# A change to a kernel

A Trainium2 kernel in Tile. Each change is traced through the code before it is run; then its result is given, and at the end why.

## The inputs

From the reference program:

~~~python
D_MODEL = 1024
BATCH = 1
SEQ = 1024
DEPTH = 2
DEC_BATCH = 8
DEC_SEQ = 4
PAST_LEN = 256
PAGE_SIZE = 128
N_EVEN = (DEPTH + 1) // 2
N_ODD = DEPTH // 2
D_A = D_MODEL // 2
N_BLK_A = 8
CONV_W = 4
RG_C = 8.0
DH_B = 64
H_B = (D_MODEL // 2) // DH_B
W_B = H_B * DH_B
DIL_PATTERNS = ((128, 1), (512, 4), (2048, 16))
WIN_MAX = 2048
DH_C = 64
H_C = (D_MODEL // 2) // (2 * DH_C)
W_C = H_C * 2 * DH_C
DK_D = 128
DV_D = 128
H_D = (D_MODEL // 2) // DV_D
W_DK = H_D * DK_D
W_D = H_D * DV_D
CHUNK_D = 16
N_BUCKETS = 32
T5_MAX_DIST = 2048
N_BIAS = H_B
Q_BLK = 128
IN_AB = 2 * D_A + 4 * W_B
OUT_AB = D_A + W_B
IN_CD = 4 * W_C + 2 * W_DK + 2 * W_D
OUT_CD = W_C + W_D
EPS = 1e-6
NEG = -1e30
kernel_name = 'hawk_longnet_diff_hgrn2_hybrid_step'
~~~

The reference program's inputs, by name, type and shape:

~~~text
x_prompt: float32 [1, 1024, 1024]
x_sample: float32 [8, 4, 1024]
state_conv_a: float32 [1, 8, 3, 512]
state_h_a: float32 [1, 8, 512]
cache_win_k: float32 [1, 8, 256, 8, 64]
cache_win_v: float32 [1, 8, 256, 8, 64]
cache_k_c: float32 [1, 20, 128, 4, 128]
cache_v_c: float32 [1, 20, 128, 4, 128]
state_s_d: float32 [1, 8, 4, 128, 128]
page_table: int32 [8, 2]
norm_g: float32 [2, 1024]
norm_final: float32 [1024]
rel_bias: float32 [32, 8]
w_in_ab: float32 [1, 1024, 3072]
conv_w_a: float32 [1, 4, 512]
conv_b_a: float32 [1, 512]
w_r_a: float32 [1, 8, 64, 64]
b_r_a: float32 [1, 8, 64]
w_i_a: float32 [1, 8, 64, 64]
b_i_a: float32 [1, 8, 64]
lam_a: float32 [1, 512]
w_out_ab: float32 [1, 1024, 1024]
w_in_cd: float32 [1, 1024, 4096]
lam_c: float32 [1, 4, 64]
subln_c: float32 [1, 128]
lb_d: float32 [2, 512]
gnorm_d: float32 [1, 128]
w_out_cd: float32 [1, 1024, 1024]
~~~

## The kernel

This version passes the check below. Parts that the changes do not touch are left out, as marked.

~~~python
import math
from contextlib import ExitStack
import numpy as np
import concourse.bass as bass
import concourse.tile as tile
from concourse import mybir
F32 = mybir.dt.float32
F32R = mybir.dt.float32r
I32 = mybir.dt.int32
U32 = mybir.dt.uint32
AF = mybir.ActivationFunctionType
ALU = mybir.AluOpType
PSUM = bass.MemoryType.PSUM
DRAM = bass.MemoryType.DRAM
P = 128
D = 1024
KC = D // P
SEQ = 1024
NB = 8
TS = 4
NS = NB * TS
NT = SEQ + NS
PAST = 256
CUT = 640
BLKS = ((0, 256), (256, 384), (640, 416))
TT = [(128 * i, 128) for i in range(8)] + [(SEQ, NS)]
NEG = -1e30
EPS = 1e-6
LAM_INIT = 0.8 - 0.6 * math.exp(-0.3)
LL = 1152
# ... lines 31 to 42 left out
def _constants():
    f = np.float32
    delta = 1023 - np.arange(LL)
    oh = np.zeros((32, LL), f)
    oh[_bucket(delta), np.arange(LL)] = 1
    cnt = (delta <= 128).astype(int) + ((delta % 4 == 0) & (delta <= 512)) + ((delta % 16 == 0) & (delta <= 2048))
    cnt = np.where(delta >= 0, cnt, 0)
    lb = np.where(cnt > 0, np.log(np.maximum(cnt, 1)), NEG).astype(f)
    lc = np.where(delta >= 0, 0, NEG).astype(f)
    line = np.ascontiguousarray(np.broadcast_to(np.stack([lb, lc])[None], (8, 2, LL)).astype(f))
# ... lines 53 to 68 left out
    csel = np.zeros((P, 2), f)
# ... lines 70 to 81 left out
class Trunk:
    def __init__(self, tc, I, O):
        self.tc, self.nc, self.I, self.O = tc, tc.nc, I, O
        self.n = 0
        self.ph = ""
        self.early = {}
# ... lines 88 to 94 left out
    def T(self, pool, shape, dt, tag, **kw):
        return pool.tile(shape, dt, tag=tag, name=self.nm(tag), **kw)
    def setup(self):
        nc, I = self.nc, self.I
        cp = self.cp
        T = self.T
        self.ident = T(cp, [P, P], F32, "ident")
# ... lines 102 to 105 left out
        self.eps = T(cp, [P, 1], F32, "eps")
        nc.vector.memset(self.eps, EPS)
    def setup_a_load(self, sp):
        nc, I, T, cp = self.nc, self.I, self.T, self.cp
        self.flip = T(cp, [P, P], F32, "flip")
        nc.sync.dma_start(self.flip, I["c_flip"])
        if True:
            rows = T(sp, [46, P], F32, "rows")
            r = 0
            pos = {}
            def load(name, ap, n):
                nonlocal r
                nc.sync.dma_start(rows[r:r + n, :], ap)
                pos[name] = r
                r += n
            load("conv_w", I["conv_w_a"].rearrange("o t (j p) -> (o t j) p", p=P), 16)
            load("conv_b", I["conv_b_a"].rearrange("o (j p) -> (o j) p", p=P), 4)
            load("b_r", I["b_r_a"].rearrange("o (j a) d -> (o j) (a d)", a=2), 4)
            load("b_i", I["b_i_a"].rearrange("o (j a) d -> (o j) (a d)", a=2), 4)
            load("lam", I["lam_a"].rearrange("o (j p) -> (o j) p", p=P), 4)
            load("lb", I["lb_d"].rearrange("o (j p) -> (o j) p", p=P), 8)
            load("subln", I["subln_c"], 1)
            load("gnorm", I["gnorm_d"], 1)
            self.pos = pos
            st_rows = T(sp, [32, 512], F32, "st_rows")
# ... lines 131 to 202 stand in the diff
        nc.sync.dma_start(oh, I["c_oh"])
# ... lines 204 to 219 stand in the diff
        return self.tpsum() if self.ph == "a" and self.npj % 2 else self.T(self.ps_p, [P, 512], F32, "pj")
    def tpsum(self):
        return self.T(self.ps_t, [P, 512], F32, "tp")
    def line_ap(self, m, off, dims):
        ln = self.lines[m][0]
        return bass.AP(ln.tensor, ln.offset + off, dims)
    def rms(self, pool, ss, log):
# ... lines 227 to 236 stand in the diff
        eng.tensor_scalar(v, ss, 1.0 / D, EPS, ALU.mult, ALU.add)
        yield o
        if log:
            nc.scalar.activation(u, v, AF.Ln)
            yield o
            nc.scalar.activation(r, u, AF.Exp, scale=-0.5)
            yield o
        else:
            nc.scalar.activation(u, v, AF.Sqrt)
            nc.vector.reciprocal(r, u)
        eng.tensor_tensor(u, r, r, ALU.mult)
        yield o
        if eng is nc.gpsimd:
            eng.tensor_tensor(u, u, v, ALU.mult)
            yield o
            eng.tensor_scalar(u, u, -0.5, 1.5, ALU.mult, ALU.add)
            yield o
            eng.tensor_tensor(o, u, r, ALU.mult)
            yield o
            return
        nc.vector.scalar_tensor_tensor(u, u, -0.5, v, ALU.mult, ALU.mult)
        yield o
        nc.vector.scalar_tensor_tensor(o, u, 1.5, r, ALU.add, ALU.mult)
        yield o
    def norm_rows(self, pool, x, rows, g, out):
        nc = self.nc
        ss = self.T(pool, [P, 1], F32, "nss")[:rows]
# ... lines 264 to 266 left out
    def norm_last(self, pool, x, g, out, store):
        nc = self.nc
        halves = slice(0, D // 2), slice(D // 2, D)
        ss = self.T(pool, [P, 2], F32, "nss2")
# ... lines 271 to 293 left out
    def to_xt(self, xn, rows, t0, pools=None):
# ... lines 295 to 304 left out
    def gain(self, pool, ap_row, tag):
        g = self.T(pool, [P, D], F32, tag)
        self.nc.sync.dma_start(g, bass.AP(ap_row.tensor, ap_row.offset, [[0, P], [1, D]]))
        return g
# ... lines 309 to 322 left out
    def spend(self, engine, cost, after=0.0):
# ... lines 324 to 326 left out
        self.ops, self.late, self.units = {}, [], 0.0
# ... lines 328 to 331 left out
        for _ in self.projection(*jobs):
            pass
    def projection(self, *jobs):
# ... lines 335 to 340 left out
        for t0, n in BLKS:
            for (hi, lo), (_, _, evac) in zip(ws, jobs):
                ps = self.pj()
                xh_, xl_ = self.xt(t0, n)
                for k in range(KC):
                    xh, xl = xh_[:, k], xl_[:, k]
# ... lines 347 to 378 left out
    def later(self, dt, f, key=None):
        self.late.append((self.clk["pe"] + dt, f, key))
        self.late.sort(key=lambda x: x[0])
# ... lines 382 to 395 left out
    def qkv(self, w, cols, outs, j, split):
        nc, T = self.nc, self.T
# ... lines 398 to 401 left out
        V = T(self.ap_, [P, 8, split, 2, P // split], F32R, "V")
# ... lines 403 to 418 left out
        Q = []
# ... lines 420 to 461 left out
        self.ops[j] = (Q, Kh, Kl, V, ready)
    def qk_pair(self, w, cols, outs, j, V):
        nc, T = self.nc, self.T
        cv, cq, ck = cols
        (kp, ks_), _ = outs
        Q, K = (T(self.ap_, [P, 2, SEQ], F32R, x) for x in ("Q2", "K2"))
# ... lines 468 to 494 left out
        self.ops[j] = (Q, K, V, ready)
# ... lines 496 to 500 left out
        nc, T = self.nc, self.T
        nk = P * (qb + 1)
        st = T(self.ap_, [P, 6], F32, "sst")
# ... lines 504 to 523 left out
    def score_steps(self, j, bts, qb, prs):
        nc, T = self.nc, self.T
        nk = P * (qb + 1)
        box = []
        def segment(s):
            Q, K, _, _ = self.ops[j]
# ... lines 530 to 568 left out
        nc, T = self.nc, self.T
        pt = self.tpsum()
# ... lines 571 to 577 left out
        ph = T(self.ap_, [P, 512], F32R, "PH")
# ... lines 579 to 586 left out
        nc, T = self.nc, self.T
# ... lines 588 to 616 left out
        nc, T = self.nc, self.T
# ... lines 618 to 667 left out
        rows, held = [0.0] * len(order), {}
# ... lines 669 to 716 left out
        for _ in fill:
            pass
    def sample_attn(self, m, load_k, load_v, is_c):
        nc, T, tc = self.nc, self.T, self.tc
        sp = self.sp
# ... lines 722 to 742 left out
        bs, bn, pr = sc1[:, 2688:2944], sc1[:, 2944:3008].rearrange("p (g s) -> p g s", g=2), sc1[:, 3008:3296]
        wx, per, most = (16, 4, 2048) if is_c else (32, 2, 1536)
        rows = 2 * wx
        def at(g, f, b):
# ... lines 747 to 749 left out
        left = most + 8 * rows
# ... lines 751 to 759 left out
        for g in range(2):
            sc = T(self.ps_s, [P, 512], F32, "sc")
# ... lines 762 to 825 left out
        for g in range(2):
# ... lines 827 to 832 left out
            for b4 in range(4):
# ... lines 834 to 836 left out
                before = rows * (b4 % per)
                ob = banks[b4 // per][:before + rows]
                for hf in range(2):
                    for v in parts(vr[:, hf]):
                        o = at(g, hf, b4)
                        nc.tensor.matmul(ob, sc2[:, o - before:o + rows], v, start=False, stop=(hf == 1),
                                         skip_group_check=True)
                    yield
            out = T(self.ps_v, [P, 512], F32, "pv")
            ev = T(self.wp, [P, 2, 512], F32, "wraw")
            for q, ob in enumerate(banks):
                nc.scalar.copy(ev[:, q], ob)
# ... lines 849 to 855 left out
                    r = slice(64 * a, 64 * a + 64)
                    nc.vector.tensor_copy(self.ys[r, :, 16 * g:16 * g + 16].rearrange("p j (q x) -> p j q x", q=2),
                                          out[r, :128].rearrange("p (q j a x) -> p j q a x", q=2, j=4, a=2)[:, :, :, a])
    def jobs_a(self, j, w):
        nc = self.nc
        XP = SEQ + 3 + NB * 7
        xp = self.T(self.tp_, [P, XP], F32, "xp")
        xs = xp[:, SEQ + 3:].rearrange("p (b r) -> p b r", b=NB)
        def evac(ps, t0, n):
            m = min(n, SEQ - t0)
# ... lines 866 to 872 stand in the diff
        pc, pos = self.pc, self.pos
        nc.gpsimd.memset(xp[:, 0:3], 0.0)
        nc.gpsimd.tensor_copy(xs[:, :, 0:3], self.stA[:, j, 0:24].rearrange("p (b r) -> p b r", b=NB))
        cs = self.cs[:, j]
        nc.gpsimd.tensor_copy(cs[:, 0:3], xp[:, SEQ:SEQ + 3])
        nc.gpsimd.tensor_copy(cs[:, 3:27].rearrange("p (b r) -> p b r", b=NB), xs[:, :, 4:7])
        xc = T(pool, [P, NT], F32, "xc")
        cw = [pc[:, pos["conv_w"] + 4 * t + j:pos["conv_w"] + 4 * t + j + 1] for t in range(4)]
        cb = pc[:, pos["conv_b"] + j:pos["conv_b"] + j + 1]
        xcs = xc[:, SEQ:].rearrange("p (b t) -> p b t", b=NB)
        for o, i in ((xc[:, :SEQ], lambda t: xp[:, t:t + SEQ]), (xcs, lambda t: xs[:, :, t:t + 4])):
            nc.vector.tensor_scalar(o, i(0), cw[0], cb, ALU.mult, ALU.add)
            for t in range(1, 4):
                nc.vector.scalar_tensor_tensor(o, i(t), cw[t], o, ALU.mult, ALU.add)
        return xc
    def mixer_a(self, j, bw, xc):
        nc, T, pool = self.nc, self.T, self.tq_
        pc, pos = self.pc, self.pos
        cs = self.cs[:, j]
        gt = []
        for which, bname in ((0, "b_r"), (1, "b_i")):
            g = T(pool, [P, NT], F32, f"gate{which}")
            for t0, n in BLKS:
                ps = T(self.ps_s, [P, 512], F32, "sc")
                nc.tensor.matmul(ps[:, :n], bw[:, which, j], xc[:, t0:t0 + n], start=True, stop=True)
                nc.scalar.activation(g[:, t0:t0 + n], ps[:, :n], AF.Sigmoid, bias=pc[:, pos[bname] + j:pos[bname] + j + 1])
# ... lines 899 to 903 left out
        nc.scalar.activation(aa, r, AF.Exp, scale=self.sp8[:, 1, j:j + 1])
# ... lines 905 to 925 left out
    def gate(self, w, c0, pool, tag, tanh):
        g, job = self.gate_job(w, c0, pool, tag, tanh)
        self.project(job)
        return g
    def gate_job(self, w, c0, pool, tag, tanh):
        nc = self.nc
        g = self.T(pool, [P, NT], F32, tag)
        def evac(ps, t0, n):
            o = g[:, t0:t0 + n]
            if tanh:
                nc.scalar.activation(o, ps, AF.Tanh, scale=0.5)
                nc.vector.scalar_tensor_tensor(o, o, 1.0, ps, ALU.add, ALU.mult)
            else:
                nc.scalar.activation(o, ps, AF.Sigmoid)
                nc.vector.tensor_tensor(o, o, ps, ALU.mult)
        return g, (w, c0, evac)
# ... lines 942 to 950 left out
    def operands(self, early, halves, i):
        nc = self.nc
        t0, rows = TT[i]
# ... lines 954 to 961 left out
        def space():
            return early.tile([P, 4, P], F32, tag="yin", name=self.nm("yin"), bufs=2)[:, :, :rows]
# ... lines 964 to 966 left out
        def rest():
# ... lines 968 to 974 left out
    def out_proj(self, early, pool, ws, halves, resid, sink, steps, new_xt, first):
        nc, T = self.nc, self.T
        order = list(range(KC)) if halves[0] is not None else [4, 5, 6, 7, 0, 1, 2, 3]
        for i in (0, 1, 2, 3, 4, 5, 6, 8, 7):
# ... lines 979 to 988 left out
            if i:
                yh, yl, rest = self.operands(early, halves, i)
            else:
                yh, yl, rest = first
# ... lines 993 to 1014 left out
        nc, T = self.nc, self.T
# ... lines 1016 to 1028 left out
        nc, T = self.nc, self.T
        sq = T(pool, [P, NT], F32, "hsq")
# ... lines 1031 to 1038 left out
        made = [split(*b) for b in BLKS[:ahead]]
# ... lines 1040 to 1048 left out
        nc.scalar.activation(sq, sq, AF.Exp, scale=-0.5)
        nc.vector.scalar_tensor_tensor(o, o, self.gnh, sq, ALU.mult, ALU.mult)
    def head_norm_sample(self, o, gcol, pool):
        nc, T = self.nc, self.T
        sq = T(pool, [P, 4, NS], F32, "shn")
        flat = sq.rearrange("p j x -> p (j x)")
        nc.scalar.activation(sq, o, AF.Square)
        ps = T(self.ps_s, [P, 512], F32, "sc")
# ... lines 1057 to 1061 left out
        nc, T, pool = self.nc, self.T, self.tp_
# ... lines 1063 to 1071 left out
        V = T(pool, [P, 9, P], F32, "VD")
# ... lines 1073 to 1094 left out
        self.ops[j] = q, qa, kk, V, tot, ready
# ... lines 1096 to 1114 left out
    def mixer_d(self, j, y):
        nc, T, pool = self.nc, self.T, self.tp_
        CH = 8
        qs = 0.5 * 128 ** -0.5
        q, qa, kk, V, tot, ready = self.ops[j]
        att = T(pool, [P, CH, P], F32, "att")
        atS = T(pool, [NS, NS], F32, "atS")
        at = [ready[0] + 1.2]
# ... lines 1123 to 1200 left out
        for g in range(2):
            acc = None
            for i in range(4):
# ... lines 1204 to 1221 left out
                S = S2
# ... lines 1223 to 1272 left out
        for _ in fill:
            pass
    def run(self, ctx):
        nc, tc, T, I, O = self.nc, self.tc, self.T, self.I, self.O
        self.cp = ctx.enter_context(tc.tile_pool(name="const", bufs=1))
        self.dp = ctx.enter_context(tc.tile_pool(name="scratch", bufs=1, space=DRAM))
        self.ps_p = ctx.enter_context(tc.tile_pool(name="ps_p", bufs=2, space=PSUM))
        self.ps_s = ctx.enter_context(tc.tile_pool(name="ps_s", bufs=3, space=PSUM))
        self.ps_t = ctx.enter_context(tc.tile_pool(name="ps_t", bufs=2, space=PSUM))
        self.ps_v = ctx.enter_context(tc.tile_pool(name="ps_v", bufs=1, space=PSUM))
        self.xp = ctx.enter_context(tc.tile_pool(name="xt", bufs=1))
        self.X = {}
        for part in range(2):
            self.new_xt(part)
        wp = ctx.enter_context(tc.tile_pool(name="w", bufs=2))
        class Weights:
            def tile(s, shape, dt, tag, name):
                return wp.tile(shape, dt, tag=tag, name=name, bufs=3 if tag == "wraw" else 2)
        self.wp = Weights()
        x1d = T(self.dp, [NT, D], F32, "x1d")
        yd = [T(self.dp, [4, P, NT], F32, f"yd{i}") for i in range(2)]
        def xrow(i):
            t0, rows = TT[i]
            return I["x_prompt"][0, t0:t0 + rows] if i < 8 else I["x_sample"].rearrange("b t d -> (b t) d")
        self.ph = "n"
        self.grow = T(self.wp, [P, D], F32, "wraw")[0:1]
        nc.scalar.dma_start(self.grow, I["norm_g"][0:1, :])
        nc.scalar.preload_act_table_set("natural_log_exp_and_others")
        stA = ExitStack()
        self.yp = stA.enter_context(tc.tile_pool(name="tAy", bufs=2))
        self.tp_ = stA.enter_context(tc.tile_pool(name="tAx", bufs=2))
# ... lines 1304 to 1310 stand in the diff
            nc.scalar.dma_start(x1d[t0:t0 + rows], x1[:rows])
            self.to_xt(xn, rows, t0)
        with ExitStack() as st:
            sample = self.phase_b(st)
            self.ph = "o"
            self.finish_layer(I["w_out_ab"][0], (yd[0], None), I["norm_g"][1], xrow, sink0, sample, None, True)
        self.phase_d(yd[1])
        def sink1(i, t0, rows, x2, xn, c=slice(0, D)):
            nc.sync.dma_start(O["y_p"][t0:t0 + rows, c] if i < 8 else O["y_s"], xn[:rows])
        with ExitStack() as st:
            sample = self.phase_c(st)
            self.ph = "p"
            self.finish_layer(I["w_out_cd"][0], (None, yd[1]), I["norm_final"],
                              lambda i: x1d[TT[i][0]:TT[i][0] + TT[i][1]], sink1, sample, self.sublnS, False)
    def normed(self, pool, xrow, jobs):
        nc, T, I = self.nc, self.T, self.I
        w, early = I["w_in_ab"][0], {}
        ss = T(pool, [P, 9], F32, "ss")
        nc.gpsimd.memset(ss, 1.0)
        ops, at = [], {}
        lat = 0.15
        rank = 0
        def op(name, engine, cost, deps, f):
# ... lines 1334 to 1353 stand in the diff
        load_x(3)
        load_w(1)
# ... lines 1356 to 1361 stand in the diff
        def square(i):
            sq = self.T(pool, [P, D], F32, "sq", bufs=1)
            nc.scalar.activation(sq[:TT[i][1]], xs[i][:TT[i][1]], AF.Square, accum_out=ss[:TT[i][1], i:i + 1])
        g = [T(self.ps_v, [P, 512], F32, "pv"), T(self.ps_s, [P, 512], F32, "sc")]
        def gain(h):
            nc.tensor.matmul(g[h], self.ones[0:1, :], self.grow[:, 512 * h:512 * h + 512], start=True, stop=True)
        idle = T(self.ps_s, [P, 512], F32, "sc")
# ... lines 1369 to 1391 stand in the diff
                    rt[i] = o[:, i - i0:i - i0 + 1]
            e = small[0]
# ... lines 1394 to 1407 stand in the diff
                        vals[i, h] = pt.rearrange("p (i t) -> p i t", i=4)[:, :, :rows]
                    def high(i=i, h=h, t0=t0, rows=rows):
                        nc.scalar.copy(self.xt(t0, rows)[0][:, 4 * h:4 * h + 4, :], vals[i, h])
                    def low(i=i, h=h, t0=t0, rows=rows):
# ... lines 1412 to 1427 stand in the diff
            for jb, (_, _, evac) in enumerate(jobs):
                bank = []
                for k in range(KC):
                    def products(k=k, jb=jb, t0=t0, m=m, bank=bank):
                        if k == 0:
                            bank.append(T(self.ps_p, [P, 512], F32, "pj")[:, :m])
                        hi, lo = early[jb]
                        xh, xl = (x[:, k] for x in self.xt(t0, m))
# ... lines 1436 to 1461 stand in the diff
    def finish_layer(self, w_out, halves, gain, resid, sink, sample, norm, new_xt):
        with ExitStack() as ph:
            o1 = ph.enter_context(self.tc.tile_pool(reuse_waits="tile", name=self.nm("o"), bufs=1))
            op = ph.enter_context(self.tc.tile_pool(reuse_waits="tile", name=self.nm("o"), bufs=1))
            o2 = ph.enter_context(self.tc.tile_pool(reuse_waits="tile", name=self.nm("ob"), bufs=2))
            ws = {}
            for k in range(KC):
                kk = k if halves[0] is not None else (k + 4) % KC
                ws[kk] = self.out_weight(o1 if k < 5 else op, w_out, kk, k > 3 or k % 2)
                if k == 4:
                    first = self.operands(op, halves, 0)
            steps = self.sample_part(o2, sample, norm)
            g = self.gain(op, gain, "gain")
            def done(i, t0, rows, x1):
                xn = self.T(op, [P, D], F32, "xn")
                if i == 7 and not new_xt:
                    return self.norm_last(o2, x1, g, xn, lambda c: sink(i, t0, rows, x1[:, c], xn[:, c], c))
                self.norm_rows(o2, x1, rows, g, xn)
                sink(i, t0, rows, x1, xn)
            self.out_proj(op, o2, ws, halves, resid, done, steps, new_xt, first)
    def phase_a(self, yd, ph, first):
        nc, tc, T, I, O = self.nc, self.tc, self.T, self.I, self.O
        self.ph = "a"
        w = I["w_in_ab"][0]
        if True:
            self.tq_ = ph.enter_context(tc.tile_pool(name="tA", bufs=2))
            one = ph.enter_context(tc.tile_pool(name="tA1", bufs=1))
            bw = T(one, [P, 2, 4, P], F32, "bw")
# ... lines 1490 to 1493 left out
                    nc.sync.dma_start(bw[64 * a:64 * a + 64, which, :, 64 * a:64 * a + 64], wv[a])
            self.cs = T(self.cp, [P, 4, 36], F32, "cs")
            chunks = [first]
            xc = self.conv_a(0, *first[2:4])
            sp = ph.enter_context(tc.tile_pool(name="setup2", bufs=1))
            with tc.manual_schedule(engines={mybir.EngineType.PE}):
                for j in range(4):
                    if j < 3:
                        chunks.append(self.jobs_a(j + 1, w))
                        self.project(chunks[j + 1][0])
# ... lines 1504 to 1512 stand in the diff
                    nc.gpsimd.tensor_tensor(y, y, chunks[j][4], ALU.mult)
                    nc.sync.dma_start(yd[j], y)
    def ends_a(self):
        nc, O, T = self.nc, self.O, self.T
        pt = T(self.ps_s, [P, 512], F32, "sc")
        for j in range(4):
            nc.tensor.transpose(pt[:36, P * j:P * j + P], self.cs[:, j], self.ident)
        rows = T(self.ap_, [P, 512], F32, "kst")[:36]
        nc.scalar.copy(rows, pt[:36])
        nc.sync.dma_start(O["conv_a_p"], rows[0:3])
# ... lines 1523 to 1525 left out
    def open_attention(self, st):
        self.sm = st.enter_context(self.tc.tile_pool(name=self.nm("y"), bufs=1))
        self.Y = self.T(self.sm, [P, 2, SEQ], F32, "Y")
        self.ys = self.T(self.sm, [P, 4, NS], F32, "ys")
        self.yraw, self.yb = (self.T(self.dp, [2, P, SEQ], F32, f"{self.ph}y{i}") for i in range(2))
    def attention(self, m, w, cq, ck, cv, cg, kname, vname, split, groups, norm):
        nc, T, O = self.nc, self.T, self.O
        y = self.Y
        with ExitStack() as ph:
# ... lines 1535 to 1544 left out
            early = ph.enter_context(self.tc.tile_pool(name=self.nm("at"), bufs=2))
            outer = ph.enter_context(self.tc.tile_pool(name=self.nm("at"), bufs=2))
            late = ph.enter_context(self.tc.tile_pool(name=self.nm("at"), bufs=2))
            bufs = {"Q2": 3 - m, "K2": 2, "Kh": 3, "Kl": 2, "Pr": 1 + m, "t32": 3 - m, "P0": 1, "P1": 1, "sst": 8, "pvt": 1, "hn": 1, "kst": 2}
# ... lines 1549 to 1557 left out
            def fill():
                for j in range(1, 4):
                    yield from proj(j)
                for j in range(4):
                    g, job = self.gate_job(w, cg + P * j, self.ap_, "t32", True)
# ... lines 1563 to 1582 left out
            def after(j):
# ... lines 1584 to 1589 left out
                def half(i):
# ... lines 1591 to 1594 left out
                    def rest():
# ... lines 1596 to 1625 left out
        self.sp = pool
# ... lines 1627 to 1632 left out
        nc, tc, T, I, O = self.nc, self.tc, self.T, self.I, self.O
        self.ph = "b"
# ... lines 1635 to 1642 left out
        nc, tc, T, I, O = self.nc, self.tc, self.T, self.I, self.O
        self.ph = "c"
# ... lines 1645 to 1654 left out
            def load(b, t):
                for hf in range(2):
                    i = 2 * b + hf
                    nc.gpsimd.indirect_dma_start(t[:, hf], None, src, bass.IndirectOffsetOnAxis(ap=idx[:, i:i + 1], axis=0))
# ... lines 1659 to 1662 left out
        nc, tc, T, I, O = self.nc, self.tc, self.T, self.I, self.O
        self.ph = "d"
# ... lines 1665 to 1693 left out
                def evac(ps, t0, n):
                    g = T(self.tp_, [P, 416], F32, "g")[:, :n]
                    nc.scalar.activation(g, ps, AF.Tanh, scale=0.5)
                    nc.vector.scalar_tensor_tensor(g, g, 1.0, ps, ALU.add, ALU.mult)
                    nc.vector.tensor_tensor(y[:, j, t0:t0 + n], y[:, j, t0:t0 + n], g, ALU.mult)
# ... lines 1699 to 1716 left out
def build(nc, inputs):
    arrays, I, O = {}, {}, {}
    for name, a in list(inputs.items()) + list(_constants().items()):
        a = np.ascontiguousarray(a)
        arrays[f"in_{name}_dram"] = a
        I[name] = nc.dram_tensor(f"in_{name}_dram", a.shape, mybir.dt.from_np(a.dtype), kind="ExternalInput").ap()
# ... lines 1723 to 1735 left out
~~~

## The check

Each version is built for the chip and then run in the instruction-level simulator with its race detector on. The run must end, and the outputs must be finite and agree with the reference within bounds. A version can fail by a data race, a semaphore race, a deadlock, NaN or inf, wrong values, a read of memory that it has not written, or a refusal by the build. The simulator fills memory that was never written with NaN and refuses most reads of bytes that still belong to an earlier tile. Tile gives a tile its slot at its first write; tiles of one tag take their slots in the order in which the code first writes them, while other ready work may be reordered; a deadlock over slots is found when the kernel is built.

## Change 1, to the kernel above

~~~diff
--- before.py
+++ after.py
@@ -131,72 +131,78 @@
             nc.sync.dma_start(st_rows[0:24], I["state_conv_a"].rearrange("o b r c -> (o b r) c"))
             nc.sync.dma_start(st_rows[24:32], I["state_h_a"].rearrange("o b c -> (o b) c"))
             self.rows, self.st_rows = rows, st_rows
-    def setup_a(self):
-        nc, I, T, cp = self.nc, self.I, self.T, self.cp
+            self.lc = T(sp, [P, 4, 64], F32, "lc")
+            nc.sync.dma_start(self.lc, bass.AP(I["lam_c"].tensor, 0, [[0, P], [64, 4], [1, 64]]))
+            self.csel = T(sp, [P, 2], F32, "csel")
+            nc.sync.dma_start(self.csel, I["c_csel"])
+    def setup_a(self, sp, idle):
+        nc, T, cp = self.nc, self.T, self.cp
         pos, rows, st_rows, r = self.pos, self.rows, self.st_rows, 42
-        with ExitStack() as st:
-            sp = st.enter_context(self.tc.tile_pool(name="setup", bufs=1))
-            self.pc = T(cp, [P, 46], F32, "pc")
-            pt = self.tpsum()
-            nc.tensor.transpose(pt[:, :r], rows[:r], self.ident[:r, :r])
-            nc.vector.tensor_copy(self.pc[:, :r], pt[:, :r])
-            self.stA = T(cp, [P, 4, 32], F32, "stA")
-            pt = self.tpsum()
-            for j in range(4):
-                nc.tensor.transpose(pt[:, 32 * j:32 * j + 32], st_rows[:, P * j:P * j + P], self.ident[:32, :32])
-            nc.vector.tensor_copy(self.stA.rearrange("p j c -> p (j c)"), pt[:, :128])
-            lam = self.pc[:, pos["lam"]:pos["lam"] + 4]
-            w = T(sp, [P, 8, 4], F32, "w")
-            nc.vector.tensor_scalar(w[:, 0], lam, -1.0, 0.0, ALU.mult, ALU.max)
-            nc.vector.tensor_scalar(w[:, 1], lam, -1.0, None, ALU.mult)
-            nc.vector.tensor_tensor(w[:, 1], w[:, 1], lam, ALU.min)
-            nc.scalar.activation(w[:, 2], w[:, 1], AF.Exp)
-            nc.vector.tensor_scalar(w[:, 3], w[:, 2], 1.0, None, ALU.add)
-            nc.scalar.activation(w[:, 4], w[:, 3], AF.Ln)
-            nc.vector.tensor_scalar(w[:, 5], w[:, 3], -1.0, 1e-30, ALU.add, ALU.max)
-            nc.vector.reciprocal(w[:, 6], w[:, 5])
-            nc.vector.tensor_tensor(w[:, 4], w[:, 4], w[:, 6], ALU.mult)
-            nc.vector.tensor_scalar(w[:, 7], w[:, 3], 1.0, None, ALU.is_equal)
-            nc.vector.tensor_tensor(w[:, 4], w[:, 4], w[:, 7], ALU.max)
-            nc.vector.tensor_tensor(w[:, 2], w[:, 2], w[:, 4], ALU.mult)
-            self.sp8 = T(cp, [P, 2, 4], F32, "sp8")
-            nc.vector.tensor_tensor(w[:, 0], w[:, 0], w[:, 2], ALU.add)
-            nc.vector.tensor_scalar(self.sp8[:, 0], w[:, 0], 8.0, None, ALU.mult)
-            nc.vector.tensor_scalar(self.sp8[:, 1], w[:, 0], -8.0, None, ALU.mult)
-    def setup_b(self, sp):
-        nc, I, T, cp, pos = self.nc, self.I, self.T, self.cp, self.pos
-        lb0 = self.pc[:, pos["lb"]:pos["lb"] + 4]
-        lb1 = self.pc[:, pos["lb"] + 4:pos["lb"] + 8]
+        V, A = nc.vector, nc.scalar
+        self.pc = pc = T(cp, [P, 46], F32, "pc")
+        self.stA = T(cp, [P, 4, 32], F32, "stA")
+        self.sp8 = T(cp, [P, 2, 4], F32, "sp8")
         self.lb = T(cp, [P, 3, 4], F32, "lb")
+        self.nlam = T(cp, [P, 1], F32, "nlam")
+        self.crow = T(cp, [P, 1], F32, "crow")
+        self.gnh = T(cp, [P, 1], F32, "gnh")
+        self.sublnS = T(cp, [P, 1], F32, "sublnS")
+        w = T(sp, [P, 8, 4], F32, "w")
         v = T(sp, [P, 4, 4], F32, "v")
-        nc.vector.tensor_tensor(v[:, 0], lb0, lb1, ALU.max)
-        nc.vector.tensor_tensor(v[:, 1], lb0, v[:, 0], ALU.subtract)
-        nc.vector.tensor_tensor(v[:, 2], lb1, v[:, 0], ALU.subtract)
-        nc.scalar.activation(v[:, 1:3], v[:, 1:3], AF.Exp)
-        nc.vector.tensor_tensor(v[:, 0], v[:, 1], v[:, 2], ALU.add)
-        nc.vector.reciprocal(v[:, 3], v[:, 0])
-        nc.vector.tensor_tensor(self.lb[:, 0], v[:, 2], v[:, 3], ALU.mult)
-        nc.vector.tensor_scalar(self.lb[:, 1], self.lb[:, 0], -0.5, 0.5, ALU.mult, ALU.add)
-        nc.vector.tensor_scalar(self.lb[:, 2], self.lb[:, 0], 0.5, -0.5, ALU.mult, ALU.add)
-        nc.vector.tensor_scalar(self.lb[:, 0], self.lb[:, 0], 0.5, 0.5, ALU.mult, ALU.add)
-        lc = T(sp, [P, 4, 64], F32, "lc")
-        nc.sync.dma_start(lc, bass.AP(I["lam_c"].tensor, 0, [[0, P], [64, 4], [1, 64]]))
         pr = T(sp, [P, 2, 64], F32, "pr")
         s2 = T(sp, [P, 2], F32, "s2")
-        nc.vector.tensor_tensor(pr[:, 0], lc[:, 0], lc[:, 1], ALU.mult)
-        nc.vector.tensor_tensor(pr[:, 1], lc[:, 2], lc[:, 3], ALU.mult)
-        nc.vector.tensor_reduce(s2, pr, mybir.AxisListType.X, ALU.add)
-        nc.scalar.activation(s2, s2, AF.Exp)
-        self.nlam = T(cp, [P, 1], F32, "nlam")
-        nc.vector.scalar_tensor_tensor(self.nlam, s2[:, 1:2], -LAM_INIT, s2[:, 0:1], ALU.add, ALU.subtract)
-        csel = T(sp, [P, 2], F32, "csel")
-        nc.sync.dma_start(csel, I["c_csel"])
-        self.crow = T(cp, [P, 1], F32, "crow")
-        nc.vector.scalar_tensor_tensor(self.crow, csel[:, 1:2], self.nlam, csel[:, 0:1], ALU.mult, ALU.add)
-        self.gnh = T(cp, [P, 1], F32, "gnh")
-        nc.vector.tensor_scalar(self.gnh, self.pc[:, pos["gnorm"]:pos["gnorm"] + 1], 0.5, None, ALU.mult)
-        self.sublnS = T(cp, [P, 1], F32, "sublnS")
-        nc.vector.tensor_scalar(self.sublnS, self.pc[:, pos["subln"]:pos["subln"] + 1], 1.0 - LAM_INIT, None, ALU.mult)
+        lam = pc[:, pos["lam"]:pos["lam"] + 4]
+        lb0 = pc[:, pos["lb"]:pos["lb"] + 4]
+        lb1 = pc[:, pos["lb"] + 4:pos["lb"] + 8]
+        bank = [idle[:, P:]]
+        def turn():
+            nc.tensor.transpose(bank[0][:, :r], rows[:r], self.ident[:r, :r])
+            for j in range(4):
+                nc.tensor.transpose(bank[0][:, 128 + 32 * j:160 + 32 * j], st_rows[:, P * j:P * j + P], self.ident[:32, :32])
+        lc, csel, lb = self.lc, self.csel, self.lb
+        first = [
+            ("pe", turn),
+            ("dve", lambda: V.tensor_copy(pc[:, :r], bank[0][:, :r])),
+            ("dve", lambda: V.tensor_copy(self.stA.rearrange("p j c -> p (j c)"), bank[0][:, 128:256])),
+            ("dve", lambda: V.tensor_scalar(w[:, 1], lam, -1.0, None, ALU.mult)),
+            ("dve", lambda: V.tensor_tensor(w[:, 1], w[:, 1], lam, ALU.min)),
+            ("act", lambda: A.activation(w[:, 2], w[:, 1], AF.Exp)),
+            ("dve", lambda: V.tensor_tensor(v[:, 0], lb0, lb1, ALU.max)),
+            ("dve", lambda: V.tensor_tensor(v[:, 1], lb0, v[:, 0], ALU.subtract)),
+            ("dve", lambda: V.tensor_tensor(v[:, 2], lb1, v[:, 0], ALU.subtract)),
+            ("dve", lambda: V.tensor_scalar(w[:, 3], w[:, 2], 1.0, None, ALU.add)),
+            ("act", lambda: A.activation(v[:, 1:3], v[:, 1:3], AF.Exp)),
+            ("act", lambda: A.activation(w[:, 4], w[:, 3], AF.Ln)),
+            ("dve", lambda: V.tensor_tensor(pr[:, 0], lc[:, 0], lc[:, 1], ALU.mult)),
+            ("dve", lambda: V.tensor_tensor(pr[:, 1], lc[:, 2], lc[:, 3], ALU.mult)),
+            ("dve", lambda: V.tensor_reduce(s2, pr, mybir.AxisListType.X, ALU.add)),
+            ("act", lambda: A.activation(s2, s2, AF.Exp)),
+        ]
+        rest = [
+            lambda: V.tensor_scalar(w[:, 0], lam, -1.0, 0.0, ALU.mult, ALU.max),
+            lambda: V.tensor_scalar(w[:, 5], w[:, 3], -1.0, 1e-30, ALU.add, ALU.max),
+            lambda: V.reciprocal(w[:, 6], w[:, 5]),
+            lambda: V.tensor_tensor(w[:, 4], w[:, 4], w[:, 6], ALU.mult),
+            lambda: V.tensor_scalar(w[:, 7], w[:, 3], 1.0, None, ALU.is_equal),
+            lambda: V.tensor_tensor(w[:, 4], w[:, 4], w[:, 7], ALU.max),
+            lambda: V.tensor_tensor(w[:, 2], w[:, 2], w[:, 4], ALU.mult),
+            lambda: V.tensor_tensor(w[:, 0], w[:, 0], w[:, 2], ALU.add),
+            lambda: V.tensor_scalar(self.sp8[:, 0], w[:, 0], 8.0, None, ALU.mult),
+            lambda: V.tensor_scalar(self.sp8[:, 1], w[:, 0], -8.0, None, ALU.mult),
+            lambda: V.tensor_tensor(v[:, 0], v[:, 1], v[:, 2], ALU.add),
+            lambda: V.reciprocal(v[:, 3], v[:, 0]),
+            lambda: V.tensor_tensor(lb[:, 0], v[:, 2], v[:, 3], ALU.mult),
+            lambda: V.tensor_scalar(lb[:, 1], lb[:, 0], -0.5, 0.5, ALU.mult, ALU.add),
+            lambda: V.tensor_scalar(lb[:, 2], lb[:, 0], 0.5, -0.5, ALU.mult, ALU.add),
+            lambda: V.tensor_scalar(lb[:, 0], lb[:, 0], 0.5, 0.5, ALU.mult, ALU.add),
+            lambda: V.scalar_tensor_tensor(self.nlam, s2[:, 1:2], -LAM_INIT, s2[:, 0:1], ALU.add, ALU.subtract),
+            lambda: V.scalar_tensor_tensor(self.crow, csel[:, 1:2], self.nlam, csel[:, 0:1], ALU.mult, ALU.add),
+            lambda: V.tensor_scalar(self.gnh, pc[:, pos["gnorm"]:pos["gnorm"] + 1], 0.5, None, ALU.mult),
+            lambda: V.tensor_scalar(self.sublnS, pc[:, pos["subln"]:pos["subln"] + 1], 1.0 - LAM_INIT, None, ALU.mult),
+        ]
+        return first, rest
+    def setup_b(self, sp):
+        nc, I, T, cp = self.nc, self.I, self.T, self.cp
         oh = T(sp, [32, LL], F32, "oh")
         rb = T(sp, [32, 8], F32, "rb")
         lm = T(sp, [8, 2, LL], F32, "lm")
@@ -204,16 +210,16 @@
         nc.sync.dma_start(rb, I["rel_bias"])
         nc.sync.dma_start(lm, I["c_line"])
         self.lines = []
-        def lines():
-            for o in range(0, LL, 384):
-                pt = T(self.ps_v, [P, 512], F32, "pv") if o == 0 else self.tpsum()
-                nc.tensor.matmul(pt[:8, :384], rb, oh[:, o:o + 384], start=True, stop=True)
+        def lines(o):
+            pt = T(self.ps_v, [P, 512], F32, "pv")
+            nc.tensor.matmul(pt[:8, :384], rb, oh[:, o:o + 384], start=True, stop=True)
+            for m in range(2):
+                nc.vector.tensor_tensor(lm[:, m, o:o + 384], pt[:8, :384], lm[:, m, o:o + 384], ALU.add)
+            if o + 384 == LL:
                 for m in range(2):
-                    nc.vector.tensor_tensor(lm[:, m, o:o + 384], pt[:8, :384], lm[:, m, o:o + 384], ALU.add)
-            for m in range(2):
-                ln = T(self.dp, [8, LL], F32, f"line{m}")
-                nc.sync.dma_start(ln, lm[:, m])
-                self.lines.append(ln)
+                    ln = T(self.dp, [8, LL], F32, f"line{m}")
+                    nc.sync.dma_start(ln, lm[:, m])
+                    self.lines.append(ln)
         return lines
     def pj(self):
         self.npj += 1
@@ -227,10 +233,10 @@
         for o in self.rms_steps(pool, ss, log):
             pass
         return o
-    def rms_steps(self, pool, ss, log=True, eng=None):
+    def rms_steps(self, pool, ss, log=True, eng=None, **kw):
         nc = self.nc
         n = ss.shape[1]
-        s = self.T(pool, [P, 4, n], F32, "nrm")
+        s = self.T(pool, [P, 4, n], F32, "nrm", **kw)
         rows = ss.shape[0]
         v, r, u, o = (s[:rows, i] for i in range(4))
         eng = eng or nc.vector
@@ -866,7 +872,11 @@
             nc.scalar.copy(xp[:, 3 + t0:3 + t0 + m], ps[:, :m])
             if m < n:
                 nc.scalar.copy(xs[:, :, 3:7], ps[:, m:n].rearrange("p (b t) -> p b t", b=NB))
-        gg, job = self.gate_job(w, 512 + P * j, self.yp, "gg", False)
+        if self.ph == "n":
+            gg = self.T(self.yp, [P, NT], F32, "gg")
+            job = w, 512 + P * j, lambda ps, t0, n: nc.scalar.copy(gg[:, t0:t0 + n], ps)
+        else:
+            gg, job = self.gate_job(w, 512 + P * j, self.yp, "gg", False)
         return (w, P * j, evac), job, xp, xs, gg
     def conv_a(self, j, xp, xs):
         nc, T, pool = self.nc, self.T, self.tq_
@@ -1304,7 +1314,6 @@
         first = self.jobs_a(0, I["w_in_ab"][0])
         with tc.tile_pool(name="pre", bufs=2) as pre:
             self.normed(pre, xrow, first[:2])
-            self.setup_a()
         self.phase_a(yd[0], stA, first)
         stA.close()
         def sink0(i, t0, rows, x1, xn):
@@ -1334,20 +1343,20 @@
             ops.append((name, engine, cost, deps, f, rank))
         xs = [pool.tile([P, D], F32, tag="x", name=self.nm("x"), bufs=9) for _ in TT]
         xn, rt, xg, vals = {}, {}, {}, {}
-        t = 1.68
-        def load(name, f, cost=1.46):
+        t = 1.75
+        def load(name, f, cost=1.4):
             nonlocal t
             f()
             t += cost
             at[name] = t + 0.85
         def load_x(i):
-            load(f"x{i}", lambda: nc.sync.dma_start(xs[i][:TT[i][1]], xrow(i)), 1.46 if i < 8 else 0.36)
+            load(f"x{i}", lambda: nc.sync.dma_start(xs[i][:TT[i][1]], xrow(i)), 1.5 if i < 8 else 0.4)
         def load_w(i):
             early[i] = self.T(self.wp, [P, KC, P], F32, "wraw")
-            load(f"w{i}", lambda: nc.sync.dma_start(early[i], w[:, jobs[i][1]:jobs[i][1] + P].rearrange("(k p) c -> p k c", p=P)))
+            load(f"w{i}", lambda: nc.sync.dma_start(early[i], w[:, jobs[i][1]:jobs[i][1] + P].rearrange("(k p) c -> p k c", p=P)), 2.2)
         load_x(0)
         load("id", self.setup, 0.18)
-        at["grow"] = 3.0
+        at["grow"] = 3.4
         load_x(1)
         load_w(0)
         load_x(2)
@@ -1356,6 +1365,8 @@
         for i in range(4, 9):
             load_x(i)
         self.setup_a_load(pool)
+        at["small"] = 24.0
+        at.update(x0=4.1, id=4.1, x1=6.3, w0=9.3, x2=10.3, x3=11.7, w1=13.8, x4=14.8, x5=16.2, x6=17.6, x7=18.8, x8=19.3)
         def tile(i):
             rows = TT[i][1]
             xn[i] = pool.tile([P, D], F32, tag="xn", name=self.nm("xn"), bufs=3)[:rows]
@@ -1369,23 +1380,22 @@
         def keep_up(n):
             for _ in range(n):
                 nc.tensor.matmul(idle[:, :P], self.ones, self.ones, start=True, stop=True)
-        op("idle0", "pe", 2.0, [], lambda: keep_up(5))
-        op("gb0", "pe", 1.7, ["grow"], lambda: gain(0))
-        op("gb1", "pe", 1.3, ["gb0"], lambda: gain(1))
-        op("idle1", "pe", 1.7, ["gb1"], lambda: keep_up(8))
+        rank = -3
+        op("gb0", "pe", 1.85, ["grow"], lambda: gain(0))
+        op("gb1", "pe", 1.85, ["gb0"], lambda: gain(1))
         def scaled(i):
             rows, r = TT[i][1], rt[i]
             tile(i)
             for h in range(2):
                 c = slice(512 * h, 512 * h + 512)
                 nc.vector.scalar_tensor_tensor(xn[i][:, c], xs[i][:rows, c], r[:rows], g[h][:rows], ALU.mult, ALU.mult)
-        for i0, i1 in ((0, 1), (1, 2), (2, 4), (4, 5), (5, 7), (7, 9)):
-            rank = i0 - 0.0
+        for i0, i1 in [(i, i + 1) for i in range(7)] + [(7, 9)]:
+            rank = i0 - 1.5
             for i in range(i0, i1):
-                op(f"sq{i}", "act", 1.1, [f"x{i}"], lambda i=i: square(i))
+                op(f"sq{i}", "act", 1.2, [f"x{i}"], lambda i=i: square(i))
             before = [f"sq{i}" for i in range(i0, i1)]
             small = ("dve", nc.vector) if i0 < 2 else ("pool", nc.gpsimd)
-            steps = self.rms_steps(pool, ss[:, i0:i1], eng=small[1])
+            steps = self.rms_steps(pool, ss[:, i0:i1], eng=small[1], bufs=9)
             def step(steps=steps, i0=i0, i1=i1):
                 o = next(steps)
                 for i in range(i0, i1):
@@ -1394,14 +1404,15 @@
             for n, e in enumerate((e, "act", "act", e, e, e) + ((e,) if e == "pool" else ())):
                 op(f"r{i0}.{n}", e, 0.2 if e == "act" else 0.16, before, step)
                 before = [f"r{i0}.{n}"]
+            rank = i0 - 1.4
             for i in range(i0, i1):
-                op(f"xn{i}", "dve", 1.25, before + ["gb1"], lambda i=i: scaled(i))
+                op(f"xn{i}", "dve", 1.4, before + ["gb1"], lambda i=i: scaled(i))
             for i in range(i0, i1):
                 rank = i
                 t0, rows = TT[i]
                 for h in range(2):
                     def turn(i=i, h=h, rows=rows):
-                        pt = self.tpsum() if h == 0 else T(self.ps_s, [P, 512], F32, "sc")
+                        pt = T(self.ps_s, [P, 512], F32, "sc") if (2 * i + h) % 3 == 2 else self.tpsum()
                         for n in range(4):
                             c = 4 * h + n
                             nc.tensor.transpose(pt[:, P * n:P * n + rows], xn[i][:, P * c:P * c + P], self.ident[:rows, :rows])
@@ -1412,16 +1423,28 @@
                         hi, lo = (x[:, 4 * h:4 * h + 4, :] for x in self.xt(t0, rows))
                         nc.vector.tensor_tensor(lo, vals[i, h], hi.bitcast(F32), ALU.subtract)
                     s = 1.0 if i < 8 else 0.3
-                    op(f"t{i}{h}", "pe", 0.43 * s, [f"xn{i}", "id"] + ([f"xl{i - 2 - h}{h}"] if i >= 2 + h else []), turn)
+                    op(f"t{i}{h}", "pe", 0.43 * s, [f"xn{i}", "id"] + ([f"xl{(2 * i + h - 3) // 2}{(2 * i + h - 3) % 2}"] if 2 * i + h >= 3 else []), turn)
+                    rank = i + 0.8
                     op(f"xh{i}{h}", "act", 0.48 * s, [f"t{i}{h}"], high)
+                    rank = i
                     op(f"xl{i}{h}", "dve", 0.61 * s, [f"xh{i}{h}"], low)
             if i0 < 2:
-                rank = (-0.5, 2.5)[i0]
+                rank = (0.5, 2.5)[i0]
                 hi, lo = (T(self.wp, [P, KC, P], F32R, x) for x in ("whi", "wlo"))
                 op(f"wh{i0}", "act", 0.95, [f"w{i0}"], lambda hi=hi, raw=early[i0]: nc.scalar.copy(hi, raw))
-                op(f"wl{i0}", "pool", 2.31, [f"wh{i0}"],
+                op(f"wl{i0}", "pool", 2.4, [f"wh{i0}"],
                    lambda hi=hi, lo=lo, raw=early[i0]: nc.gpsimd.tensor_tensor(lo, raw, hi.bitcast(F32), ALU.subtract))
                 early[i0] = hi, lo
+        rank = 25
+        first, rest = self.setup_a(pool, idle)
+        before = ["small"]
+        for n, (e, f) in enumerate(first):
+            op(f"su{n}", e, {"pe": 0.6, "act": 0.22, "dve": 0.18}[e], before, f)
+            before = [f"su{n}"]
+        rank = 30
+        for n, f in enumerate(rest):
+            op(f"sv{n}", "dve", 0.18, before, f)
+            before = [f"sv{n}"]
         before, n, rank = [], 0, 20
         for b, (t0, m) in enumerate(BLKS):
             tiles = [i for i in range(9) if t0 <= TT[i][0] < t0 + m]
@@ -1436,26 +1459,41 @@
                         nc.tensor.matmul(bank[0], hi[:, k], xh, start=(k == 0), stop=False)
                         nc.tensor.matmul(bank[0], lo[:, k], xh, start=False, stop=False)
                         nc.tensor.matmul(bank[0], hi[:, k], xl, start=False, stop=(k == KC - 1))
+                    rank = 20
                     op(f"p{n}.{k}", "pe", 3 * m / 2200, before + [f"xl{i}{k // 4}" for i in tiles] + [f"wl{jb}"]
                        + ([f"e{n - 2}"] if n >= 2 else []), products)
                     before = [f"p{n}.{k}"]
-                op(f"e{n}", "act", m / 1200 + (0.4 if jb else 0.1), before + (["r7.2"] if jb else []), lambda evac=evac, bank=bank, t0=t0, m=m: evac(bank[0], t0, m))
+                rank = -2.9
+                op(f"e{n}", "act", m / 1200 + 0.1, before, lambda evac=evac, bank=bank, t0=t0, m=m: evac(bank[0], t0, m))
                 n += 1
         dma = set(at)
-        busy = {e: [] for e in ("act", "dve", "pool", "pe")}
-        plan = []
-        for name, e, cost, deps, f, _ in sorted(ops, key=lambda o: o[5]):
-            s = max([0.0] + [at[d] + (0.0 if d in dma or e == 'pe' and d[0] == 'p' else lat) for d in deps])
-            for a, b in busy[e]:
-                c = cost
-                if s + c <= a + 1e-6:
-                    break
-                s = max(s, b)
-            c = cost
-            busy[e].append((s, s + c))
-            busy[e].sort()
-            at[name] = s + c
+        engines = ("act", "dve", "pool", "pe")
+        busy = {e: [] for e in engines}
+        free = dict.fromkeys(engines, 0.0)
+        plan, left = [], sorted(ops, key=lambda o: o[5])
+        while left:
+            best = None
+            for e in engines:
+                for o in left:
+                    if o[1] == e and all(d in at for d in o[3]):
+                        s = max([free[e]] + [at[d] + (0.0 if d in dma or e == "pe" and d[0] == "p" else lat) for d in o[3]])
+                        if best is None or (s, o[5]) < best[:2]:
+                            best = s, o[5], o
+            s, _, o = best
+            name, e, cost, _, f, _ = o
+            left.remove(o)
+            busy[e].append((s, s + cost))
+            free[e] = at[name] = s + cost
             plan.append((s, len(plan), name, f))
+        warm, free = 10.8, 1.0
+        for s, e in busy["pe"]:
+            if free < warm:
+                k = int((s - free - 0.1) / 0.43)
+            else:
+                k = int((s - free - 0.25) / 0.22)
+            if k > 0:
+                plan.append((free, len(plan), "idle", lambda k=k: keep_up(k)))
+            free = e
         with self.tc.manual_schedule(engines={getattr(mybir.EngineType, e) for e in ("PE", "Activation", "DVE", "Pool")}):
             for s, _, name, f in sorted(plan, key=lambda x: x[:2]):
                 f()
@@ -1504,9 +1542,14 @@
                         after = self.conv_a(j + 1, *chunks[j + 1][2:4])
                     if j == 0:
                         lines = self.setup_b(sp)
-                    if j == 2:
-                        lines()
+                    if j:
+                        lines(384 * (j - 1))
                     y = self.mixer_a(j, bw, xc)
+                    if j == 0:
+                        g = chunks[0][4]
+                        sg = T(one, [P, NT], F32, "sg")
+                        nc.scalar.activation(sg, g, AF.Sigmoid)
+                        nc.gpsimd.tensor_tensor(g, g, sg, ALU.mult)
                     if j < 3:
                         self.project(chunks[j + 1][1])
                         xc = after
~~~

### Trace

1. The hunks, in order.
   - `setup_a_load`: adds `lc` and `csel` tiles in pool `pre`, and their loads.
   - `setup_a`: becomes two lists of closures, `first` (16) and `rest` (20). It transposes into `idle[:, P:]` instead of `tp` tiles. `lb`, `nlam`, `crow`, `gnh` and `sublnS` move in from `setup_b`.
   - `lines(o)`: one 384-column piece per call, tag `pv`.
   - `rms_steps`: passes `bufs` on to `nrm`.
   - `jobs_a`: in phase `n`, `gg` receives raw sums.
   - `run`: drops the call `self.setup_a()`.
   - `normed`: new times and ranks, groups of one tile up to 6 and then (7,9), transposes rotating `tp, tp, sc`, a greedy list planner, and idle matmuls inserted in PE gaps.
   - `phase_a`: `lines(384 * (j - 1))` for j = 1..3, and a late sigmoid of chunk 0's gate through a new tile `sg`.

2. Does every relocated value have a writer before its first read? `self.lc` and `self.csel` are set in `setup_a_load(pool)`, and `self.setup_a(pool, idle)` is called later in `normed`. Both use `pre`, which is open until `normed` returns. `rows` receives 16+4+4+4+4+8+1+1 = 42 rows, and `turn` reads `rows[:r]` with r = 42. `st_rows` receives 24 + 8 = 32. The reads of `pc` and `stA` in `conv_a` follow the whole plan. Closed.

3. Is the arithmetic the same after reordering? In `first`, `w1` = min(-lam, lam), `w2` = exp, `w3` = w2+1, `w4` = ln. In `rest`, `w5`, `w6`, `w4*w6`, `w7`, the max, `w2*w4`, `w0+w2` and both scalings come in the old order. `v[:, 0]` holds the maximum until both subtractions are done, and the sum overwrites it only in `rest`. `lb[:, 0]` is read for rows 1 and 2 before its own in-place update. `s2` is exponentiated before `nlam`, and `nlam` precedes `crow`. The values match.

4. Can idle matmuls spoil the transposes in their bank? `keep_up` writes columns 0..127 of `idle`; `turn` writes columns 128..169 and 256..383. They are disjoint within 512. Each `start=True` clears written-bits over the bank, yet the Trainium skill's PSUM page says only bits are cleared and unwritten bytes keep their data, readable by VectorE. Nothing accumulates in this bank. DVE reading while PE writes the same bank would be a collision, but both accesses go through the one tile `idle`, and Tile serializes a same-bank pair of two engines within a tensor. An idle batch emitted between `turn` and the copies merely delays the copies.

5. Are there enough PSUM slots? `ps_s` has 3: `g[1]`, `idle` and one for rotating transposes. With m = 2i+h, `sc` is taken by m = 2, 5, 8, 11, 14, 17; `tp` (2 slots) by 0, 1, 3, 4, 6, 7 and so on. The listed dependency is `xl` of m-3: m = 3 names `xl00`, m = 5 names `xl10`, m = 17 names `xl70`. For every m this is the previous user of a slot of the same tag. `pj` keeps its `e{n-2}` edge on 2 slots. `pv` is held by `g[0]` until the last scaled tile, and `lines` takes it only in `phase_a`.

6. Can the planner order a wait behind itself? It places an operation only after all its named dependencies, so named edges are acyclic. The edge it does not name is `xn`, with 3 slots: `xn{i}` on DVE waits for `t{i-3}0` and `t{i-3}1`. Those need `xl` up to m = 2(i-3)+1-3 = 2i-8. For i = 3, m is negative, so nothing on DVE is needed. For i = 5, m = 2 (`xl10`) must precede `xn5` on DVE. `x5` lands at 16.2 in the model; `xn1` runs about 11.5 to 12.9 and `xl10` follows around 15, while `xn5` cannot be ready before about 19.5. It precedes.

7. The last trip is tighter, since `xn7` and `xn8` share rank 5.6. `xn8` needs `xl40` (m = 8) earlier on DVE. `xl40` has rank 4, so it wins if ready. Its chain is `xn4`, `t40`, `xh40`. `xh40` has rank 4.8, ahead of `sq7` and `sq8` at 5.5 on ACT. `xn8` becomes ready only after `sq8` and seven pool/ACT steps, about 23 to 24 or later, and `xn6` and `xn7` take 2.8 of DVE time first. One transpose round trip is about 2 per three banks, so `xl40` should be placed earlier. A hand estimate leaves little doubt, though it is not a full simulation of the plan.

8. Does the planner ever find no candidate? Every dependency is either an operation name or a key of `at`: `small`, `grow`, `id`, `x0..x8`, `w0`, `w1`. The `e{n}` operations no longer name `r7.2`. All `xl` and `wl` names are created. The idle loop walks `busy["pe"]`, appended in time order; the first gap, 1.0 to 3.4, gives k = int(2.3/0.43) = 5, and the gap between `gb0` and `gb1` gives 0. An idle batch starts at the end of the preceding PE operation, so it sorts before the next one.

9. Generators: the DVE path of `rms_steps` has six yields and six operations; the pool path has seven and seven. Eight `nrm` tiles against `bufs=9` cannot exhaust slots. The group (7,9) reads `ss` columns preset to 1.0, so the unused rows of tile 8 are finite.

10. `gg` raw: `first` is made with `self.ph = "n"`, so `evac` is a copy of [P, m] into `gg[:, t0:t0+n]`, with blocks 256+384+416 = 1056 = NT covering it all. At j = 0 `sg` = sigmoid(g) and `g` = g*sg run after `mixer_a`, before `y` is multiplied by `chunks[0][4]`. That is what the old `evac` computed. Chunks 1..3 are made in phase `a` and keep the old gate. Operands on GpSimd are all SBUF.

11. `lines`: o = 0, 384, 768 for j = 1, 2, 3; 768+384 = 1152 = LL, so both `line` tiles are stored once, at j = 3, with all three pieces added. `setup_b` runs at j = 0 and defines `lines` first. The single `pv` slot makes each matmul after the first wait for the previous one's two DVE additions, which depend only on that previous matmul and the `lm` load.

12. Space: `sg` adds 1056*4 = 4224 bytes in `tA1`, while `setup2` loses about 2 KiB. `pre` gains around 4 KiB. Tiles of other open pools lie in omitted lines, so no total can be formed.

13. Weighing: no certain fault appears. The riskiest new access is the use of `idle` as both the filler's and the set-up transposes' bank, closed by the disjoint slices `idle[:, :P]` and `idle[:, P:]` in one tracked tile. Left over are the unnamed `xn` slot edge, where a cycle would be a deadlock, and SBUF space. The forecast is a pass.

Verdict before the run: it passes the check (chance of passing: 77 in 100).

### Result

The version passed the check. It also gave the right result on a Trainium2 chip.

## Why change 1 passed

A near version deadlocked:

~~~text
DeadlockException: Deadlock detected!
Tile nsc_87_434 (needed by I-435, InstMatmult from kernel.py::1412) is waiting for a slot of tag 'sc' of pool 'ps_s' (bufs=3); all of that tag's slots are held by nsc_32_148, nsc_33_149, nsc_79_394.
Tile awhi_105_703 (needed by I-705, InstTensorCopy from kernel.py::327) is waiting for a slot of tag 'whi' of pool 'w' (bufs=2); all of that tag's slots are held by nwhi_34_150, nwhi_36_152.
Tile oXh1_943_5204 (needed by I-5207, InstMemset from kernel.py::742) is waiting for a slot of tag 'Xh1' of pool 'xt' (bufs=1); all of that tag's slots are held by Xh1_3_77.
[cut]
~~~

From that version to this one (the hunks that bear on the fault; 7 others are left out):

~~~diff
--- before.py
+++ after.py
@@ -136,5 +136,5 @@
             self.csel = T(sp, [P, 2], F32, "csel")
             nc.sync.dma_start(self.csel, I["c_csel"])
-    def setup_a(self, sp):
+    def setup_a(self, sp, idle):
         nc, T, cp = self.nc, self.T, self.cp
         pos, rows, st_rows, r = self.pos, self.rows, self.st_rows, 42
@@ -155,7 +155,6 @@
         lb0 = pc[:, pos["lb"]:pos["lb"] + 4]
         lb1 = pc[:, pos["lb"] + 4:pos["lb"] + 8]
-        bank = []
+        bank = [idle[:, P:]]
         def turn():
-            bank.append(T(self.ps_s, [P, 512], F32, "sc"))
             nc.tensor.transpose(bank[0][:, :r], rows[:r], self.ident[:r, :r])
             for j in range(4):
@@ -1407,5 +1413,5 @@
                 for h in range(2):
                     def turn(i=i, h=h, rows=rows):
-                        pt = self.tpsum() if h == 0 else T(self.ps_s, [P, 512], F32, "sc")
+                        pt = T(self.ps_s, [P, 512], F32, "sc") if (2 * i + h) % 3 == 2 else self.tpsum()
                         for n in range(4):
                             c = 4 * h + n
@@ -1418,6 +1424,8 @@
                         nc.vector.tensor_tensor(lo, vals[i, h], hi.bitcast(F32), ALU.subtract)
                     s = 1.0 if i < 8 else 0.3
-                    op(f"t{i}{h}", "pe", 0.43 * s, [f"xn{i}", "id"] + ([f"xl{i - 2 - h}{h}"] if i >= 2 + h else []), turn)
+                    op(f"t{i}{h}", "pe", 0.43 * s, [f"xn{i}", "id"] + ([f"xl{(2 * i + h - 3) // 2}{(2 * i + h - 3) % 2}"] if 2 * i + h >= 3 else []), turn)
+                    rank = i + 0.8
                     op(f"xh{i}{h}", "act", 0.48 * s, [f"t{i}{h}"], high)
+                    rank = i
                     op(f"xl{i}{h}", "dve", 0.61 * s, [f"xh{i}{h}"], low)
             if i0 < 2:
@@ -1428,11 +1436,10 @@
                    lambda hi=hi, lo=lo, raw=early[i0]: nc.gpsimd.tensor_tensor(lo, raw, hi.bitcast(F32), ALU.subtract))
                 early[i0] = hi, lo
-        rank = 15
-        first, rest = self.setup_a(pool)
+        rank = 25
+        first, rest = self.setup_a(pool, idle)
         before = ["small"]
         for n, (e, f) in enumerate(first):
             op(f"su{n}", e, {"pe": 0.6, "act": 0.22, "dve": 0.18}[e], before, f)
             before = [f"su{n}"]
-        made = before
         rank = 30
         for n, f in enumerate(rest):
@@ -1453,30 +1460,36 @@
                         nc.tensor.matmul(bank[0], lo[:, k], xh, start=False, stop=False)
                         nc.tensor.matmul(bank[0], hi[:, k], xl, start=False, stop=(k == KC - 1))
+                    rank = 20
                     op(f"p{n}.{k}", "pe", 3 * m / 2200, before + [f"xl{i}{k // 4}" for i in tiles] + [f"wl{jb}"]
                        + ([f"e{n - 2}"] if n >= 2 else []), products)
                     before = [f"p{n}.{k}"]
-                op(f"e{n}", "act", m / 1200 + (0.4 if jb else 0.1), before + (made if jb else []), lambda evac=evac, bank=bank, t0=t0, m=m: evac(bank[0], t0, m))
+                rank = -2.9
+                op(f"e{n}", "act", m / 1200 + 0.1, before, lambda evac=evac, bank=bank, t0=t0, m=m: evac(bank[0], t0, m))
                 n += 1
         dma = set(at)
-        busy = {e: [] for e in ("act", "dve", "pool", "pe")}
-        plan = []
-        for name, e, cost, deps, f, _ in sorted(ops, key=lambda o: o[5]):
-            s = max([0.0] + [at[d] + (0.0 if d in dma or e == 'pe' and d[0] == 'p' else lat) for d in deps])
-            for a, b in busy[e]:
-                c = cost
-                if s + c <= a + 1e-6:
-                    break
-                s = max(s, b)
-            c = cost
-            busy[e].append((s, s + c))
-            busy[e].sort()
-            at[name] = s + c
+        engines = ("act", "dve", "pool", "pe")
+        busy = {e: [] for e in engines}
+        free = dict.fromkeys(engines, 0.0)
+        plan, left = [], sorted(ops, key=lambda o: o[5])
+        while left:
+            best = None
+            for e in engines:
+                for o in left:
+                    if o[1] == e and all(d in at for d in o[3]):
+                        s = max([free[e]] + [at[d] + (0.0 if d in dma or e == "pe" and d[0] == "p" else lat) for d in o[3]])
+                        if best is None or (s, o[5]) < best[:2]:
+                            best = s, o[5], o
+            s, _, o = best
+            name, e, cost, _, f, _ = o
+            left.remove(o)
+            busy[e].append((s, s + cost))
+            free[e] = at[name] = s + cost
             plan.append((s, len(plan), name, f))
         warm, free = 10.8, 1.0
         for s, e in busy["pe"]:
             if free < warm:
-                k = int((s - free - 0.1) / 0.214)
+                k = int((s - free - 0.1) / 0.43)
             else:
-                k = int((s - free - 0.25) / 0.109 / 2)
+                k = int((s - free - 0.25) / 0.22)
             if k > 0:
                 plan.append((free, len(plan), "idle", lambda k=k: keep_up(k)))
~~~

The tightest place is tag `sc`, with `bufs=3`. `g[1]` holds a slot until the last `scaled`, and `idle` holds one because `keep_up` fills PE gaps to the end of the plan. That leaves one slot for transposes.

The near version stopped there. `I-435` comes from its `nc.tensor.transpose(pt[:, P * n:...` line. Of the holders, `nsc_32_148` and `nsc_33_149` are likely `g[1]` and `idle`; the message does not say what `nsc_79_394` is, likely an earlier odd half. That version put every odd half into `sc` but waited on `xl{i - 2 - h}{h}`, three tiles back, where one slot needs `xl` of tile i-1. Its set-up `turn` also took an `sc` tile. The report is cut, so the closing edge of the cycle is not shown.

Here `(2 * i + h) % 3 == 2` sends every third transpose to `sc` and the rest to the two `tp` slots. The dependency `2 * i + h - 3` names exactly the last user of that slot, and the list planner places a transpose only after that `xl`. Set-up uses `idle[:, P:]`. The deciding rule, a slot per live tile, comes from the code and the message. In the earlier passing kernel `idle` ended with `idle1`, which likely freed a second slot.

The trace in hindsight. The forecast was right. Step 5 decided it: it counted one rotating `sc` slot and checked that m-3 names the previous user of the slot, m = 17 giving `xl70`. Step 4 closed the shared `idle` bank. Step 12 holds in "`pre` gains around 4 KiB": with `bufs=2`, `lc`, `csel`, `w`, `v`, `pr` and `s2` take 3584 bytes and seven more `nrm` slots of 32 bytes make 3808. Step 7 left the order of `xl40` before `xn8` to a hand estimate, and step 13 kept the `xn` edge open; the result settles that edge, and the space doubt with it. The SBUF total rested on left-out lines. Step 13 ranked the `idle` bank as riskiest, while the near run points to the `sc` slots.

To carry over. When filler work keeps a PSUM tile alive through a hand-made plan, recount the slots left for the rotating tiles of its tag and check that each dependency names the last user of that same slot.
